# A change to a kernel

A Trainium2 kernel in Tile for eight cores. Each change is traced through the code before it is run; then its result is given, and at the end why.

## The inputs

From the reference program:

~~~python
D_MODEL = 1024
BATCH = 1
SEQ = 512
DEPTH = 1
CHUNK = 64
CONV_WIDTH = 31
CONV_DIM = D_MODEL
RWKV_DIM = D_MODEL
RWKV_HEAD = 64
RWKV_HEADS = RWKV_DIM // RWKV_HEAD
DECAY_LORA = 64
AAA_LORA = 64
GATE_LORA = 128
D_FF = 4 * D_MODEL
N_BRANCH = 2
RMS_EPS = 1e-6
LN_EPS = 1e-5
GN_EPS = 64e-5
RWKV_COLS = 3 * RWKV_DIM + DECAY_LORA + AAA_LORA + GATE_LORA
IN_COLS = 2 * CONV_DIM + RWKV_COLS + N_BRANCH * D_MODEL
kernel_name = 'hybrid_conformer_rwkv7_adaln_block'
_first_inputs = setup_float32
_narrow_inputs = setup_float32
~~~

The reference program's inputs, by name, type and shape, before any split over the cores:

~~~text
x: bfloat16 [1, 512, 1024]
c: bfloat16 [1, 1024]
w_ada: bfloat16 [1, 1024, 6144]
b_ada: bfloat16 [1, 6144]
g_norm1: bfloat16 [1, 1024]
w_in: bfloat16 [1, 1024, 7424]
conv_w: bfloat16 [1, 31, 1024]
conv_b: bfloat16 [1, 1024]
conv_ln_g: bfloat16 [1, 1024]
conv_ln_b: bfloat16 [1, 1024]
w_conv_pw: bfloat16 [1, 1024, 1024]
b_conv_pw: bfloat16 [1, 1024]
rwkv_mix: bfloat16 [1, 3328]
rwkv_w0: bfloat16 [1, 1024]
rwkv_w2: bfloat16 [1, 64, 1024]
rwkv_a0: bfloat16 [1, 1024]
rwkv_a2: bfloat16 [1, 64, 1024]
rwkv_g2: bfloat16 [1, 128, 1024]
rwkv_k_k: bfloat16 [1, 1024]
rwkv_k_a: bfloat16 [1, 1024]
rwkv_r_k: bfloat16 [1, 16, 64]
rwkv_gn_g: bfloat16 [1, 1024]
rwkv_gn_b: bfloat16 [1, 1024]
w_rwkv_o: bfloat16 [1, 1024, 1024]
w_out: bfloat16 [1, 1024, 1024]
g_norm2: bfloat16 [1, 1024]
w_ff1: bfloat16 [1, 1024, 4096]
w_ff2: bfloat16 [1, 4096, 1024]
g_final: bfloat16 [1024]
~~~

## The kernel

This version passes the check below. Parts that the changes do not touch are left out, as marked.

~~~python
import contextlib
import math
import numpy as np
import ml_dtypes
from concourse import mybir
import concourse.bass as bass
from concourse.libnrt import PhysicalAddress, get_dma_mask_from_physical, logical_to_physical_core_id
BF = mybir.dt.bfloat16
F32 = mybir.dt.float32
ACT = mybir.ActivationFunctionType
ALU = mybir.AluOpType
GROUPS = [list(range(8))]
A_DEC = math.exp(-0.5)
def input_shard_spec():
    ax = ("core_a", "core_b", "hbm")
    return {
        "conv_w": (None, None, ax),
        "conv_b": (None, ax),
        "rwkv_w0": (None, ax),
        "rwkv_w2": (None, None, ax),
        "rwkv_a0": (None, ax),
        "rwkv_a2": (None, None, ax),
        "rwkv_g2": (None, None, ax),
        "rwkv_k_k": (None, ax),
        "rwkv_k_a": (None, ax),
        "rwkv_r_k": (None, ax, None),
        "rwkv_gn_g": (None, ax),
        "rwkv_gn_b": (None, ax),
        "w_ff1": (None, None, ax),
        "w_ff2": (None, ax, None),
    }
def _consts():
    p = np.arange(128)[:, None]
    f64 = np.arange(64)[None, :]
    pp = p % 64
    su = (pp < f64).astype(np.float32)
    incl = (pp <= f64).astype(np.float32)
    sl = (pp > f64).astype(np.float32)
    b16 = (pp // 16 == f64 // 16).astype(np.float32)
    b32 = (pp // 32 == f64 // 32).astype(np.float32)
    f128 = np.arange(128)[None, :]
    ident = (p == f128).astype(np.float32)
    bo = (p // 64 == f128 // 64).astype(np.float32)
    tau = np.arange(65)[None, :]
    cu = (pp < tau).astype(np.float32) - (pp < 32).astype(np.float32)
    cum2 = np.concatenate([cu * (p // 64 == q) for q in range(2)], 1)
    parts = {
        "ident": ident,
        "bo": bo,
        "cen": ident - bo / 64.0,
        "sel": (p // 64 == np.arange(2)[None, :]).astype(np.float32),
        "sel64": (p // 64 == np.arange(2)[None, :]).astype(np.float32) / 64.0,
        "quadsum": (p % 32 == f128 % 32).astype(np.float32),
        "cum": cum2,
        "su": su,
        "incl": incl,
        "mDT": su * b16,
        "mE32T": su * b32 * (1 - b16),
        "mE64T": su * (1 - b32),
        "mD": sl * b16,
        "i64": (pp == f64).astype(np.float32),
    }
    off, cols, arrs = {}, 0, []
    for k, v in parts.items():
        off[k] = (cols, v.shape[1])
        cols += v.shape[1]
        arrs.append(v)
    return off, np.concatenate(arrs, 1).astype(ml_dtypes.bfloat16)
def kernel(tc, ins, outs):
    E = mybir.EngineType
    with tc.sbuf_pool(name="sb", bufs=1) as sb, tc.psum_pool(name="ps", bufs=1) as psp:
        stages = _body(tc, ins, outs, sb, psp)
        full, base = {E.PE, E.SP, E.Activation, E.DVE}, {E.PE, E.SP}
        anchors = []
        for engines in (full, full, full, full, full, {E.Pool, E.DVE, E.SP, E.Activation}):
            with contextlib.ExitStack() as es:
                if engines:
                    es.enter_context(tc.manual_schedule(engines=engines))
                for i in anchors:
                    es.enter_context(tc.issue_after(i.ins))
                anchors = next(stages, None) or []
def _body(tc, ins, outs, sb, psp):
    from concourse.kernels.custom_comms import mesh
    nc = tc.nc
    ins = {k: v[:] for k, v in ins.items()}
    out = outs[0]
    off, carr = _consts()
    cdram = nc.inline_tensor(carr, name="kconsts")
    V, S, G, PE, SP = nc.vector, nc.scalar, nc.gpsimd, nc.tensor, nc.sync
    SYNC = mybir.DependencyInfo(mybir.DependencyClass.Sync, mybir.DependencyReason.DATA)
    I32 = mybir.dt.int32
    cnt = [0]
    def T(shape, dt=BF, name=None, tag=None, bufs=None):
        if tag is None:
            return sb.tile(shape, dt, name=name)
        return sb.tile(shape, dt, name=name, tag=tag, bufs=bufs or 1)
    def P(tag, shape, dt=F32, bufs=None):
        cnt[0] += 1
        return psp.tile(shape, dt, tag=tag, name=f"{tag}{cnt[0]}", bufs=bufs)
    def PA(shape, dt=F32):
        return P("A", shape, dt, bufs=3)
    def PB(shape, dt=F32):
        return P("B", shape, dt, bufs=5)
    def gate(dma, after):
        tc.add_manual_dep(dma.ins, after.ins.name, SYNC, reason="gate")
        return dma
    RK = 0.375 ** 0.5
    def rsq(va, y, t):
        for _ in rsq_steps(va, y, t):
            pass
    def rsq_steps(va, y, t, yo=None):
        V.tensor_scalar(y.bitcast(I32), va.bitcast(I32), -0.5, 1594420397.0, ALU.mult, ALU.add)
        yield
        V.tensor_tensor(t, y, y, ALU.mult)
        yield
        V.tensor_tensor(t, t, va, ALU.mult)
        yield
        V.scalar_tensor_tensor(t, t, -2.0431732493, t, ALU.add, ALU.mult)
        yield
        V.scalar_tensor_tensor(y if yo is None else yo, t, 1.8761839244, y, ALU.add, ALU.mult)
        yield
    x_t = T([128, 4, 1024], BF, "x_t", "s_x")
    def ldx(eng, a):
        eng.dma_start(out=x_t[:, a, :], in_=ins["x"][0][a * 128:(a + 1) * 128, :])
    crow = T([8, 128], BF, "crow")
    idt = T([128, 128], BF, "idt")
    K = T([128, carr.shape[1]], BF, "K")
    wrm = T([128, 1], F32, "wrm")
    V.memset(wrm[:], 0.0)
    S.activation(wrm[:], wrm[:], ACT.Exp)
    ldx(SP, 0)
    SP.dma_start(out=crow[:], in_=ins["c"][0].rearrange("(r f) -> r f", f=128))
    SP.dma_start(out=idt[:], in_=cdram[:, 0:128])
    ldx(SP, 2)
    ldx(S, 1)
    ldx(S, 3)
    pidS = SP.partition_id()
    xo = T([128, 1024], BF, "xo")
    SP.dma_start(out=xo[0:64, :], in_=ins["x"][0][bass.ds(pidS * 64, 64), :])
    ada1 = T([128, 8, 256], BF, "ada1", "s_ada1")
    SP.dma_start(out=ada1[:], in_=ins["w_ada"][0][:, bass.ds(pidS * 256, 256)].rearrange("(k p) c -> p k c", p=128))
    wt = {}
    t = T([128, 8, 256], BF, "w_lora", "s_lora")
    SP.dma_start(out=t[:], in_=ins["w_in"][0][:, 5120:5376].rearrange("(k p) c -> p k c", p=128))
    wt["wa"], wt["g"] = t[:, :, 0:128], t[:, :, 128:256]
    ident = idt[:]
    def C(name, n=None):
        o, w = off[name]
        v = K[:, o:o + w]
        if n is not None:
            v = v.unsqueeze(1).to_broadcast([128, n, w])
        return v
    ones = T([128, 512], BF, "ones")
    V.memset(ones[:], 1.0)
    R1 = T([12, 128], BF, "R1")
    SP.dma_start(out=R1[0:3, :], in_=ins["rwkv_mix"][0, 0:3072].rearrange("(r f) -> r f", f=1024)[:, bass.ds(pidS * 128, 128)])
    SP.dma_start(out=R1[3:5, :], in_=ins["rwkv_mix"][0, 3072:3328].rearrange("(r f) -> r f", f=128))
    w2a2 = T([128, 128], BF, "w2a2")
    SP.dma_start(out=w2a2[0:64, :], in_=ins["rwkv_w2"][0])
    SP.dma_start(out=w2a2[64:128, :], in_=ins["rwkv_a2"][0])
    R2 = T([96, 128], BF, "R2")
    Rc = T([32, 128], BF, "Rc")
    V.memset(Rc[:], 0.0)
    V.memset(xo[64:128, :], 0.0)
    R3 = T([128, 128], BF, "R3")
    V.memset(R3[:], 0.0)
    cw = ins["conv_w"][0]
    g2 = T([128, 128], BF, "g2")
    G.dma_start(out=R2[0:48, :], in_=ins["b_ada"][0].rearrange("(r f) -> r f", f=128))
    G.dma_start(out=R2[48:56, :], in_=ins["g_norm1"][0].rearrange("(r f) -> r f", f=128))
    w0r = T([64, 128], BF, "w0r")
    V.memset(w0r[:], 0.0)
    for i, nm in enumerate(["rwkv_a0", "rwkv_k_k", "rwkv_k_a"]):
        G.dma_start(out=R1[5 + i:6 + i, :], in_=ins[nm])
    G.dma_start(out=w0r[0:1, :], in_=ins["rwkv_w0"])
    G.dma_start(out=R1[8:9, :], in_=ins["rwkv_r_k"].rearrange("a h j -> a (h j)"))
    G.dma_start(out=R1[9:10, :], in_=ins["rwkv_gn_g"])
    G.dma_start(out=R1[10:11, :], in_=ins["rwkv_gn_b"])
    G.dma_start(out=R1[11:12, :], in_=ins["conv_b"])
    ss1 = T([128, 5], F32, "ss1")
    V.memset(ss1[:], 1024.0)
    sqd = T([128, 2, 1024], BF, "sqd", "s_dg")
    def sq_act(a):
        S.activation(sqd[:, 0, :], x_t[:, a, :], ACT.Square, accum_out=ss1[:, a:a + 1])
    sq_act(0)
    sq_act(3)
    V.scalar_tensor_tensor(sqd[:, 1, :], x_t[:, 1, :], 1.0, x_t[:, 1, :], ALU.mult, ALU.mult, accum_out=ss1[:, 1:2])
    pc = PA([128, 8], BF)
    PE.transpose(pc[:], crow[:], idt[0:8, 0:8])
    ccol = T([128, 8], F32, "ccol")
    ce = T([128, 8], F32, "ce")
    sc = T([128, 8], BF, "sc")
    V.tensor_copy(ccol[:], pc[:])
    V.tensor_scalar(ce[:], ccol[:], -1.0, 80.0, ALU.mult, ALU.min)
    S.activation(ce[:], ce[:], ACT.Exp)
    V.tensor_scalar(ce[:], ce[:], 1.0, None, ALU.add)
    V.reciprocal(ce[:], ce[:])
    V.scalar_tensor_tensor(sqd[0:64, 1, :], xo[0:64, :], 1.0, xo[0:64, :], ALU.mult, ALU.mult, accum_out=ss1[0:64, 4:5])
    V.tensor_tensor(sc[:], ccol[:], ce[:], ALU.mult)
    sq_act(2)
    S.dma_start(out=Rc[0:15, :].rearrange("j (two c) -> j two c", two=2), in_=cw[0:30, 0:64].rearrange("(j two) c -> j two c", two=2))
    S.dma_start(out=Rc[15:16, 0:64], in_=cw[30:31, 0:64])
    S.dma_start(out=Rc[16:31, 64:128], in_=cw[0:30, 64:128].rearrange("(j two) c -> j two c", two=2)[:, 0, :])
    S.dma_start(out=Rc[16:31, 0:64], in_=cw[0:30, 64:128].rearrange("(j two) c -> j two c", two=2)[:, 1, :])
    S.dma_start(out=Rc[31:32, 64:128], in_=cw[30:31, 64:128])
    va1 = T([128, 5], F32, "va1")
    rs1 = T([128, 5], F32, "rs1")
    tn1 = T([128, 5], F32, "tn1")
    V.tensor_scalar(va1[:], ss1[:], RK / 1024, RK * 1e-6, ALU.mult, ALU.add)
    rsq(va1[:], rs1[:], tn1[:])
    def warm(n):
        pw = PB([128, 512])
        for _ in range(n):
            PE.matmul(pw[:], lhsT=ones[:, 0:128], rhs=ones[:], start=True, stop=True)
    warm(7)
    pm = PA([128, 2])
    for q in range(2):
        for k in range(8):
            PE.matmul(pm[:, q:q + 1], lhsT=ada1[:, k, q * 128:(q + 1) * 128], rhs=sc[:, k:k + 1], start=k == 0, stop=k == 7)
    mod1 = T([128, 2], F32, "mod1")
    i_mod1 = V.tensor_copy(mod1[:], pm[:])
    mg1 = T([128, 8, 2], F32, "mg1")
    mesh.tile_mesh_allgather_device(tc, mg1[:], mod1[:], "R p f -> S p R f", replica_groups=GROUPS)
    p2 = PA([128, 56], BF)
    PE.transpose(p2[:], R2[0:56, :], idt[0:56, 0:56])
    warm(2)
    col2 = T([128, 96], F32, "col2")
    wgrp = [T([128, 4, 8, 128], BF, f"wg{i}", f"s_w{i}") for i in range(2)]
    wslot = {"k": (0, 0), "r": (0, 1), "v": (0, 2), "za": (0, 3), "zb": (1, 0), "gc": (1, 1), "gr": (1, 2)}
    def load_w(name, off_c):
        g_, i_ = wslot[name]
        t = wgrp[g_][:, i_]
        src = ins["w_in"][0][:, bass.ds(pidS * 128 + off_c, 128)]
        wt[name] = t
        return SP.dma_start(out=t, in_=src.rearrange("(k p) c -> p k c", p=128))
    gate(load_w("k", 3072), i_mod1)
    dgr = T([128, 4, 128], BF, "dgr")
    dgo = T([64, 64], BF, "dgo")
    V.tensor_scalar(dgo[:], idt[0:64, 0:64], rs1[0:64, 4:5], None, ALU.mult)
    for a in range(4):
        V.tensor_scalar(dgr[:, a, :], ident, rs1[:, a:a + 1], None, ALU.mult)
    V.tensor_copy(col2[:, 0:56], p2[:])
    pho = [PA([128, 4, 64]) for _ in range(2)]
    for k in range(8):
        PE.matmul(pho[k // 4][:, k % 4, :], lhsT=xo[0:64, k * 128:(k + 1) * 128], rhs=dgo[:], start=True, stop=True)
    pxs = {}
    def trx(k):
        pxs[k] = PB([128, 512])
        for a in range(4):
            PE.matmul(pxs[k][:, a * 128:(a + 1) * 128], lhsT=x_t[:, a, k * 128:(k + 1) * 128], rhs=dgr[:, a, :], start=True, stop=True)
    trx(0)
    p1 = PA([128, 12], BF)
    PE.transpose(p1[:], R1[:], idt[0:12, 0:12])
# ... lines 254 to 261 left out
    ho = T([128, 8, 64], BF, "ho", "b14")
    def mod_evac(e, dst, src, k):
        if e:
            S.activation(dst, src, ACT.Identity, bias=md[:, k:k + 1], scale=s1[:, k:k + 1])
        else:
            V.tensor_scalar(dst, src, s1[:, k:k + 1], md[:, k:k + 1], ALU.mult, ALU.add)
    for k in range(8):
        mod_evac(k // 4, ho[:, k, :], pho[k // 4][:, k % 4, :], k)
# ... lines 270 to 274 left out
    KORD = list(range(8))
    def hev(k):
        mod_evac(k % 2 or k == 6, hT[:, k, :], pxs[k][:], k)
# ... lines 278 to 287 left out
    lall = T([128, 2, 8, 64], BF, "lall", "s_l")
    mesh.tile_mesh_allgather_device(tc, lall[:], lo[:], "R p a f -> S p a R f", replica_groups=GROUPS, stream="l")
    for k in range(2, 8):
        if k < 5:
# ... lines 292 to 299 left out
    gate(load_w("r", 2048), i_lo)
    SP.dma_start(out=K[:], in_=cdram[:])
    SP.dma_start(out=g2[:], in_=ins["rwkv_g2"][0])
    for nm, o_ in (("zb", 1024), ("za", 0), ("v", 4096), ("gc", 5376), ("gr", 6400)):
        i_ld = gate(load_w(nm, o_), i_lo)
# ... lines 305 to 310 left out
    def fill(n):
        while n > 0 and queue:
            kind, f = queue.pop(0)
            f()
            if kind:
                n -= kind
    def drain():
        while queue and queue[0][0] == 0:
            queue.pop(0)[1]()
    def need(key):
        while key not in st:
            assert queue, key
            kind, f = queue.pop(0)
            f()
    def pmm(p, name, k):
        kk = KORD[k]
        PE.matmul(p[:], lhsT=wt[name][:, kk, :], rhs=hT[:, kk, :], start=k == 0, stop=k == 7)
    def proj(name, alloc=PB):
        p = alloc([128, 512])
        for k in range(8):
            pmm(p, name, k)
        return p
    def sm_a(name, p, u):
        S.activation(u[:], p[:], ACT.Copy, scale=omix[name])
    def sm_b(name, p, u):
        V.scalar_tensor_tensor(u[:, 1:512], p[:, 0:511], mixc[name], u[:, 1:512], ALU.mult, ALU.add)
    def shift_mix(name, p):
        u = T([128, 512], BF, "u_" + name, {"wa": "b10", "g": "b11"}.get(name))
        sm_a(name, p, u)
        sm_b(name, p, u)
        return u
    st = {}
    def q_proj(name):
        def mk(k):
            def f():
                if k == 0:
                    st["p" + name] = PA([128, 512])
                pmm(st["p" + name], name, k)
            return f
        for k in range(8):
            queue.append((1, mk(k)))
    def q_op(f):
        queue.append((0, f))
# ... lines 354 to 356 left out
    def o_sma(nm, u):
        def f():
            sm_a(nm, st["p" + nm], u)
            st["u_" + nm] = 1
        return f
    def o_tz():
        S.activation(tz[:], st["pzb"][:], ACT.Tanh, scale=0.5)
# ... lines 364 to 409 left out
    Em = T([128, 8, 64], BF, "Em")
    nh_ = [slice(0, 4), slice(4, 8)]
    for i in range(2):
        S.activation(Ep[:, nh_[i], :], pcc[i][:], ACT.Exp, scale=-A_DEC)
        S.activation(Em[:, nh_[i], :], pcc[i][:, :, 1:65], ACT.Exp, scale=A_DEC)
    def tok_bcast(p, src, blocks):
        for b in blocks:
            for h in range(2):
                PE.matmul(p[h * 64:h * 64 + 64, (b - blocks[0]) * 128:(b - blocks[0] + 1) * 128], lhsT=src[:, b, h:h + 1].to_broadcast([128, 64]), rhs=ident, start=True, stop=True)
# ... lines 419 to 421 left out
    AR = T([128, 2, 8, 64], BF, "AR")
    def c3(t_):
        return t_[:].rearrange("p (n t) -> p n t", t=64)
# ... lines 425 to 447 left out
    for i, nm in enumerate(["g_norm2", "conv_ln_g", "conv_ln_b", "b_conv_pw"]):
        SP.dma_start(out=R3[8 * i:8 + 8 * i, :], in_=ins[nm][0].rearrange("(r f) -> r f", f=128))
    SP.dma_start(out=R3[32:40, :], in_=ins["g_final"].rearrange("(r f) -> r f", f=128))
    hist = [i_ld]
    def paced(dma):
        if len(hist) >= 3:
            gate(dma, hist[-3])
        hist.append(dma)
# ... lines 456 to 459 left out
    def load_big(nm):
        t = T([128, 8, 1024], BF, nm, "s_pw" if nm == "w_conv_pw" else None)
        for q_ in range(3 if nm == "w_out" else 4):
            paced(SP.dma_start(out=t[:, q_ * 2:q_ * 2 + 2, :], in_=ins[nm][0][q_ * 256:(q_ + 1) * 256, :].rearrange("(k p) c -> p k c", p=128)))
        big[nm] = t
    load_big("w_conv_pw")
    ada2 = T([128, 8, 512], BF, "ada2", "s_ada2")
    for q_ in range(2):
        paced(SP.dma_start(out=ada2[:, q_ * 4:q_ * 4 + 4, :], in_=ins["w_ada"][0][q_ * 512:(q_ + 1) * 512, bass.ds(pidS * 512 + 2048, 512)].rearrange("(k p) c -> p k c", p=128)))
    load_big("w_rwkv_o")
    load_big("w_out")
    def blk(n):
        return n // 2, (n % 2) * 64
    RA = [PB([128, 4, 64]) for h in range(2)]
    Lp = [PB([128, 4, 64]) for h in range(2)]
    HS = [slice(0, 64), slice(64, 128)]
    def hn(f):
        for n in range(8):
            b, o = blk(n)
            for h in range(2):
                f(h, n, b, o, HS[h])
# ... lines 481 to 493 left out
    for nm, lst in (("mE32T", ET32), ("mE64T", ET64)):
        for h in range(2):
            t = T([128, 4, 64], BF, f"{nm}{h}")
            G.tensor_tensor(t[:], Lr[h][:], C(nm, 4), ALU.mult)
            lst.append(t)
    def smm(dst, l, r, eye=None, add=None):
        for b in range(4):
            for o in (0, 64):
                if add is not None:
                    PE.matmul(dst[o:o + 64, b, :], lhsT=i64t[o:o + 64, :], rhs=add[o:o + 64, b, :], start=True, stop=False)
                    PE.matmul(dst[o:o + 64, b, :], lhsT=l[o:o + 64, b, :], rhs=r[o:o + 64, b, :], start=False, stop=True)
                    continue
                if eye is not None:
                    PE.matmul(dst[o:o + 64, b, :], lhsT=eye[o:o + 64, b, :], rhs=i64t[o:o + 64, :], start=True, stop=False)
                PE.matmul(dst[o:o + 64, b, :], lhsT=l[o:o + 64, b, :], rhs=r[o:o + 64, b, :], start=eye is None, stop=True)
    def evac(e, dst, src):
        return V.tensor_copy(dst, src) if e == 0 else S.copy(dst, src)
    step = [0]
    def hop(copies, adds, between=None, bal=False, split=False):
        step[0] += 1
        res, pend = [], []
        for h in range(2):
# ... lines 516 to 521 left out
            if as_:
                pa2 = PB([128, len(as_), 4, 64])
                for j, (l, r, z) in enumerate(as_):
                    smm(pa2[:, j], l, r, add=z if split and h else None)
            out_ = []
            if cs:
                t = T([128, len(cs), 4, 64], BF, f"ic{step[0]}_{h}", f"ic{h}", 3)
                evac(h if bal else 1, t[:], pc_[:])
                out_ += [t[:, j] for j in range(len(cs))]
            if as_:
# ... lines 532 to 542 left out
    AV = T([128, 4, 2, 128], BF, "AV")
# ... lines 544 to 550 left out
    def aux_AV():
        pt = PB([128, 4, 128], BF)
        for b in range(4):
            PE.transpose(pt[:, b, :], AR[:, 0, 2 * b:2 * b + 2, :].rearrange("p a t -> p (a t)"), ident)
        S.copy(AV[:, :, :, 0:64], pt[:].rearrange("p b (h j) -> p b h j", h=2))
    def aux_T(dst, src):
        pt = PB([128, 4, 128], BF)
        for b in range(4):
            PE.transpose(pt[:, b, :], src[:, b * 128:(b + 1) * 128], ident)
        S.copy(dst[:], pt[:])
    def aux_vT():
        pt = PB([128, 4, 128])
        for b in range(4):
            PE.matmul(pt[:, b, :], lhsT=u_v[:, b * 128:(b + 1) * 128], rhs=C("cen"), start=True, stop=True)
        S.copy(vT[:], pt[:])
    def aux_KM():
        ts = [PB([128, 4, 128]) for h in range(2)]
        hn(lambda h, n, b, o, hs: PE.matmul(ts[h][o:o + 64, b, :], lhsT=kh[hs, n * 64:n * 64 + 64], rhs=AR[hs, :, n, :], start=True, stop=True))
        mk = K[:, off["su"][0]:off["su"][0] + 128].unsqueeze(1).to_broadcast([128, 4, 128])
        for h in range(2):
            KM[h] = T([128, 4, 128], BF, f"KM{h}")
        V.tensor_tensor(KM[0][:], ts[0][:], mk, ALU.mult)
        S.copy(KM[1][:], ts[1][:])
        for c0, c1 in ((0, 64), (64, 128)):
            G.tensor_tensor(KM[1][:, :, c0:c1], KM[1][:, :, c0:c1], mk[:, :, c0:c1], ALU.mult)
    def aux_LM():
        ts = [PB([128, 4, 64]) for h in range(2)]
        hn(lambda h, n, b, o, hs: PE.matmul(ts[h][o:o + 64, b, :], lhsT=bh[hs, n * 64:n * 64 + 64], rhs=AR[hs, 1, n, :], start=True, stop=True))
        for h in range(2):
            LMr[h] = T([128, 4, 64], BF, f"LM{h}")
            V.tensor_tensor(LMr[h][:], ts[h][:], C("incl", 4), ALU.mult)
    def aux_pl():
        pl = PB([128, 4, 2, 64])
        for h in range(2):
            for n in range(8):
                b, o = blk(n)
                PE.matmul(pl[o:o + 64, b, h, :], lhsT=KM[h][o:o + 64, b, 0:64], rhs=vT[o:o + 64, b, h * 64:h * 64 + 64], start=True, stop=True)
        V.tensor_copy(AV[:, 0:2, :, 64:128], pl[:, 0:2])
        S.copy(AV[:, 2:4, :, 64:128], pl[:, 2:4])
    Zp = [T([128, 544], BF, f"zp{i}") for i in range(2)]
    for i in range(2):
        lo, hi = (0, 64) if i == 0 else (64, 0)
        G.memset(Zp[i][lo:lo + 64, 0:30], 0.0)
        G.memset(Zp[i][lo:lo + 64, 542:544], 0.0)
# ... lines 595 to 600 left out
    def o_zc0():
        V.tensor_scalar(tz[:], tz[:], 0.5, 0.5, ALU.mult, ALU.add)
        V.tensor_tensor(Zp[0][0:64, 30:542], st["pza"][0:64, :], tz[0:64, :], ALU.mult)
    def o_zc1():
        V.tensor_tensor(Zp[1][64:128, 30:542], st["pza"][64:128, :], tz[64:128, :], ALU.mult)
    def o_zs():
        V.tensor_copy(Zp[0][64:128, 0:542], Zp[0][0:64, 1:543])
        S.copy(Zp[1][0:64, 0:542], Zp[1][64:128, 1:543])
    def q_conv(j0, j1):
        def mk(j):
            def f():
                if j == 0:
                    st["pcv"] = PA([128, 512])
                for i in range(2):
                    PE.matmul(st["pcv"][i * 64:i * 64 + 64, :], lhsT=dg[:, i, j, :], rhs=Zp[i][:, 2 * j:2 * j + 512], start=j == 0, stop=j == 15)
            return f
        for j in range(j0, j1):
            queue.append((1, mk(j)))
    def o_cv():
        st["snz"] = S.activation(snz, st["pcv"][:].rearrange("p (d t) -> p d t", t=64), ACT.Identity, bias=c_cb)
        mesh.tile_mesh_alltoall_device(tc, rcz, snz, replica_groups=GROUPS, stream="z")
        gate(SP.dma_start(out=big["w_out"][:, 6:8, :], in_=ins["w_out"][0][768:1024, :].rearrange("(k p) c -> p k c", p=128)), st["snz"])
        st["z"] = 1
    tts = {}
    def o_gate(i, nm):
        def f():
            tt = T([128, 512], BF, "t_" + nm)
            S.activation(tt[:], st["p" + nm][:], ACT.Tanh, scale=0.5)
            tts[nm] = tt
        return f
    def o_gate2(i, nm):
        def f():
            st["sng"] = V.tensor_scalar(sng[:, :, i, :], tts[nm][:].rearrange("p (d t) -> p d t", t=64), 0.5, 0.5, ALU.mult, ALU.add)
            if i == 1:
                mesh.tile_mesh_alltoall_device(tc, rcg.rearrange("p r a t -> p r (a t)"), sng.rearrange("p r a t -> p r (a t)"), replica_groups=GROUPS, stream="g")
        return f
    u_g = T([128, 512], BF, "u_g", "b11")
# ... lines 638 to 644 left out
    def o_g1():
        G.tensor_scalar(u_g[:], g_raw, omix["g"], None, ALU.mult)
        V.scalar_tensor_tensor(u_g[:, 1:512], g_raw[:, 0:511], mixc["g"], u_g[:, 1:512], ALU.mult, ALU.add)
    def o_g2():
        S.activation(tg[:], u_g[:], ACT.Tanh, scale=0.5)
        G.tensor_scalar(tg[:], tg[:], 0.5, 0.5, ALU.mult, ALU.add)
    def o_g3():
        st["pgg"] = PA([128, 512])
        PE.matmul(st["pgg"][:], lhsT=g2[:], rhs=tg[:], start=True, stop=True)
        st["pbn"] = PA([128, 512])
        PE.matmul(st["pbn"][:], lhsT=brk[:], rhs=rk[:], start=True, stop=True)
    def o_g4():
        S.copy(gg[:], st["pgg"][:])
        S.activation(G1[:], st["pgg"][:], ACT.Copy, scale=gng)
        st["G1"] = 1
    def o_g5():
        S.copy(bon[:], st["pbn"][:])
        G.tensor_tensor(bon[:], bon[:], u_v[:], ALU.mult)
    def o_g6():
        S.activation(bon[:], bon[:], ACT.Identity, bias=gnb)
        G.tensor_tensor(B2[:], bon[:], gg[:], ALU.mult)
        st["B2"] = 1
    mod2 = T([128, 4], F32, "mod2")
    mg2 = T([128, 8, 4], F32, "mg2")
    def mod2_mm(q0, q1):
        pm2 = PB([128, q1 - q0])
        for q_ in range(q0, q1):
            for k in range(8):
                PE.matmul(pm2[:, q_ - q0:q_ - q0 + 1], lhsT=ada2[:, k, q_ * 128:(q_ + 1) * 128], rhs=sc[:, k:k + 1], start=k == 0, stop=k == 7)
        S.copy(mod2[:, q0:q1], pm2[:])
        if q1 == 4:
            mesh.tile_mesh_allgather_device(tc, mg2[:], mod2[:], "R p f -> S p R f", replica_groups=GROUPS, stream="m")
    colb = T([128, 24], BF, "colb")
    def o_p3():
        p3 = PA([128, 40])
        PE.matmul(p3[:], lhsT=R3[:], rhs=ident[:, 0:40], start=True, stop=True)
        S.copy(col2[:, 56:96], p3[:])
        S.copy(colb[:], p3[:, 8:32])
    xT = T([128, 8, 64], BF, "xT", "b1")
    def o_xT():
        pxo = PA([128, 8, 64])
        for k in range(8):
            PE.matmul(pxo[:, k, :], lhsT=xo[:, k * 128:(k + 1) * 128], rhs=ident[:, 0:64], start=True, stop=True)
        S.copy(xT[:], pxo[:])
# ... lines 689 to 697 left out
    def btw(n, *fs):
        def f():
            fill(n)
            for g_ in fs:
                g_()
        return f
    def zadd():
        for h in range(2):
            t = T([128, 4, 64], BF, f"Z1{h}")
            V.tensor_tensor(t[:], DT[h][:], C("i64", 4), ALU.add)
            Z.append(t)
    def u_rb():
        sm_b("r", st["pr"], u_r)
# ... lines 711 to 729 left out
    ZF = [zf[h][0] for h in range(2)]
    WU = []
# ... lines 732 to 743 left out
    Q = T([128, 8, 64], BF, "Q")
    Y1 = T([128, 8, 64], F32, "Y1")
    def pairs(f):
        for b in range(4):
            for par in range(2):
                for h in range(2):
                    f(par, slice(par * 64, par * 64 + 64), b, h, HS[h])
    tg_, th_ = [None, None], [None, None]
    for lst, par in ((tg_, 1), (th_, 1), (th_, 0), (tg_, 0)):
        lst[par] = PB([128, 4, 64])
    cht = PB([128, 8, 64])
    def gmm(par, os, b, h, hh):
        PE.matmul(tg_[par][hh, b, :], lhsT=WU[h][os, b, 0:64], rhs=bT[os, b, hh], start=True, stop=False)
        PE.matmul(tg_[par][hh, b, :], lhsT=i64t[os, :], rhs=i64t[os, :], start=False, stop=True)
    def hmm(par, os, b, h, hh):
        PE.matmul(th_[par][hh, b, :], lhsT=bT[os, b, hh], rhs=WU[h][os, b, 64:128], start=True, stop=False)
        PE.matmul(th_[par][hh, b, :], lhsT=kT[os, b, hh], rhs=vT[os, b, hh], start=False, stop=True)
    pairs(gmm)
    pairs(hmm)
    def hs_ev(par):
        return V.tensor_tensor(Hs[:, par::2, :], th_[par][:], dd[:, par::2].unsqueeze(2).to_broadcast([128, 4, 64]), ALU.mult)
    def gm_ev(par):
        for h in range(2):
            i_ = S.copy(Gm[par][HS[h], :, h, :], tg_[par][HS[h]])
        return i_
# ... lines 769 to 785 left out
    def gn_a(n0, n1, pv, b0):
        cs = slice(n0 * 64, n1 * 64)
        w = (n1 - n0) * 64
        pY = PB([128, w])
        for n in range(n0, n1):
            for h in range(2):
                hh = slice(h * 64, h * 64 + 64)
                PE.matmul(pY[hh, (n - n0) * 64:(n - n0) * 64 + 64], lhsT=St[hh, n, :], rhs=Q[hh, n, :], start=True, stop=True)
        V.tensor_tensor(d_[:, cs], pY[:], Y1f[:, cs], ALU.add)
        S.activation(dsq[:, cs], d_[:, cs], ACT.Square)
        def fin_():
            for b in range(n0 // 2, n1 // 2):
                PE.matmul(pv[:, b - b0, :], lhsT=dsq[:, b * 128:(b + 1) * 128], rhs=C("sel64"), start=True, stop=True)
        return fin_
    def gn_b(b0, b1, pv):
        s_ = slice(b0, b1)
        V.tensor_scalar(gv[:, s_], pv[:], RK, RK * 64e-5, ALU.mult, ALU.add)
        yield
        yield from rsq_steps(gv[:, s_], gy[:, s_], gt[:, s_], gb[:, s_])
    def gn_m(n0, n1):
        need("G1")
        cs = slice(n0 * 64, n1 * 64)
        V.tensor_tensor(dgm[:, cs], d_[:, cs], G1[:, cs], ALU.mult)
    def tokproj(w, act, o0, o1):
        p = PA([128, o1 - o0, 64])
        for o in range(o0, o1):
            for k in range(8):
                st["i_tp"] = PE.matmul(p[:, o - o0, :], lhsT=w[:, k, o * 128:(o + 1) * 128], rhs=act[:, k, :], start=k == 0, stop=k == 7)
        return p
    gps = {}
    def gn_bc(n0, n1):
        gps[n0] = PB([128, (n1 - n0) * 64])
        tok_bcast(gps[n0], gb, range(n0 // 2, n1 // 2))
    def gn_mul(n0, n1):
        cs = slice(n0 * 64, n1 * 64)
        V.tensor_tensor(dgm[:, cs], gps[n0][:], dgm[:, cs], ALU.mult)
    def gn_add(n0, n1):
        need("B2")
        cs = slice(n0 * 64, n1 * 64)
        return V.tensor_tensor(y2[:, cs], dgm[:, cs], B2[:, cs], ALU.add)
    def bc8(col, n=8):
        return col.unsqueeze(2).to_broadcast([128, n, 64])
    def bct(row, n=8):
        return row.unsqueeze(1).to_broadcast([128, n, 64])
# ... lines 830 to 833 left out
    def ln_a():
        need("z")
        pmn = PA([128, 64])
        for k in range(8):
            PE.matmul(pmn[:], lhsT=ones[:, 0:128], rhs=rcz[:, k, :], start=k == 0, stop=k == 7)
        st["mu"] = V.tensor_scalar(mu[:], pmn[:], 1.0 / 1024, None, ALU.mult)
        for q in (slice(0, 4), slice(4, 8)):
            G.tensor_tensor(dz[:, q], rcz[:, q], bct(mu[:], 4), ALU.subtract)
            S.activation(dzs[:, q], dz[:, q], ACT.Square)
    def ln_d():
        G.tensor_tensor(hzb[:, 0], dz[:], bc8(colb[:, 0:8]), ALU.mult)
# ... lines 845 to 849 left out
    def ln_b1():
        pvr = PB([128, 64])
        for k in range(8):
            PE.matmul(pvr[:], lhsT=ones[:, 0:128], rhs=dzs[:, k, :], start=k == 0, stop=k == 7)
        st["pvr"] = pvr
    def ln_b2():
# ... lines 856 to 858 left out
        xn, hz, tz2 = hzb[:, 0], hzb[:, 1], hzb[:, 2]
        hq = [slice(0, 4), slice(4, 8)]
        def ma(q):
            V.tensor_tensor(hz[:, q], xn[:, q], bct(yrb[:], 4), ALU.mult)
            if q.start == 0:
                yield
            V.tensor_tensor(hz[:, q], hz[:, q], bc8(colb[:, q.start + 8:q.stop + 8], 4), ALU.add)
            S.activation(tz2[:, q], hz[:, q], ACT.Tanh, scale=0.5)
# ... lines 867 to 872 left out
    def qmm(par, os, b, h, hh):
        PE.matmul(tq[par][hh, b, :], lhsT=WU[h][os, b, 0:64], rhs=LMr[h][os, b, :], start=True, stop=True)
# ... lines 875 to 877 left out
    def chain(n, split=False):
        if split:
            for h in range(2):
                PE.matmul(cht[HS[h], n, :], lhsT=Gm[n % 2][:, n // 2, h, :], rhs=St[:, n, :], start=True, stop=True)
        else:
            PE.matmul(cht[:, n, :], lhsT=Gm[n % 2][:, n // 2].rearrange("p h j -> p (h j)"), rhs=St[:, n, :], start=True, stop=True)
        return V.scalar_tensor_tensor(St[:, n + 1, :], cht[:, n, :], dd[:, n:n + 1], Hs[:, n, :], ALU.mult, ALU.add)
    def q_ev(par):
        V.tensor_tensor(Q[:, par::2, :], tq[par][:], AR[:, 1, par::2, :], ALU.add)
# ... lines 887 to 889 left out
    def ymm(par, os, b, h, hh):
        PE.matmul(ty[par][hh, b, :], lhsT=WU[h][os, b, 64:128], rhs=LMr[h][os, b, :], start=True, stop=False)
        PE.matmul(ty[par][hh, b, :], lhsT=vT[os, b, hh], rhs=KM[h][os, b, 64:128], start=False, stop=True)
# ... lines 893 to 950 left out
    next(lb)
    mesh.tile_mesh_alltoall_device(tc, y2r[:], y2s[:], replica_groups=GROUPS, stream="y")
    next(lb)
    next(lb)
    fill(100)
    mod2_mm(2, 4)
    o_gate2(0, "gc")()
    next(lb)
    next(lb)
    next(lb)
    o_gate2(1, "gr")()
    po = [tokproj(big["w_rwkv_o"], y2r, 4 * hf, 4 * hf + 4) for hf in range(2)]
    yc = T([128, 8, 64], BF, "yc")
    mt = T([128, 8, 64], BF, "mt", "b3")
    for i_zs in lb:
        pass
    for hf in range(2):
        os_ = slice(4 * hf, 4 * hf + 4)
        G.tensor_tensor(yc[:, os_], rcg[:, os_, 0, :], bc8(colb[:, 16 + 4 * hf:20 + 4 * hf], 4), ALU.mult)
        i_mt = V.tensor_tensor(mt[:, os_], po[hf][:], rcg[:, os_, 1, :], ALU.mult)
    G.tensor_tensor(md[:, 16:48], mg2[:].rearrange("p a b -> p (a b)"), col2[:, 16:48], ALU.add)
    gate1 = md[:, 16:24]
    s2 = T([128, 8], F32, "s2")
    G.tensor_scalar(s2[:], md[:, 32:40], 1.0, None, ALU.add)
    G.tensor_tensor(s2[:], s2[:], col2[:, 56:64], ALU.mult)
    g1s = T([128, 8], F32, "g1s")
    G.tensor_tensor(g1s[:], gate1, s2[:], ALU.mult)
    xTs = T([128, 8, 64], F32, "xTs", "f1")
    sh2b = T([128, 8], BF, "sh2b")
    G.tensor_copy(sh2b[:], md[:, 24:32])
    gfinb = T([128, 8], BF, "gfinb")
    G.tensor_copy(gfinb[:], col2[:, 88:96])
    yield [i_mt, st["i_tp"]]
    mrg = T([128, 8, 64], BF, "mrg", "b8")
    mu_ = T([128, 8, 64], BF, "mu_")
    ppw = [PB([128, 4, 64]) for hf in range(2)]
    for kq in range(2):
        for hf in range(2):
            for j in range(4):
                o = 4 * hf + j
                for k in range(4 * kq, 4 * kq + 4):
                    PE.matmul(ppw[hf][:, j, :], lhsT=big["w_conv_pw"][:, k, o * 128:(o + 1) * 128], rhs=zs[:, k, :], start=j == 0 and k == 0, stop=j == 3 and k == 7, skip_group_check=True)
    gfbc = T([128, 256], BF, "gfbc")
    for srcc, dst in ((gfinb, gfbc),):
        pb_ = PA([128, 2, 128])
        for j in range(2):
            for q in range(4):
                k = 2 * q + j
                PE.matmul(pb_[q * 32:q * 32 + 32, j, :], lhsT=srcc[:, k:k + 1].to_broadcast([128, 32]), rhs=ident, start=True, stop=True, tile_position=(0, q * 32))
        S.copy(dst[:], pb_[:].rearrange("p a b -> p (a b)"))
    half = [slice(0, 4), slice(4, 8)]
    def o_mu(hf):
        V.scalar_tensor_tensor(mu_[:, half[hf]], ppw[hf][:], 0.5, rcg[:, half[hf], 0, :], ALU.mult, ALU.mult)
    def o_add(dst, a_, b_, hf):
        V.tensor_tensor(dst[:, half[hf]], a_[:, half[hf]], b_[:, half[hf]], ALU.add)
    o_add(mt, mt, yc, 0)
    o_add(mt, mt, yc, 1)
    o_mu(0)
    o_add(mrg, mu_, mt, 0)
    o_mu(1)
    o_add(mrg, mu_, mt, 1)
    for os_ in half:
        V.tensor_tensor(xTs[:, os_], xT[:, os_], bc8(s2[:, os_], 4), ALU.mult)
    ff1 = T([128, 8, 512], BF, "ff1", "s_w0")
    for q_ in range(2):
        gate(SP.dma_start(out=ff1[:, q_ * 4:q_ * 4 + 4, :], in_=ins["w_ff1"][0][q_ * 512:(q_ + 1) * 512, :].rearrange("(k p) c -> p k c", p=128)), (st["snz"], st["sng"])[q_])
    ff2 = T([128, 4, 1024], BF, "ff2", "s_w1")
    for q_ in range(2):
        gate(SP.dma_start(out=ff2[:, q_ * 2:q_ * 2 + 2, :], in_=ins["w_ff2"][0][q_ * 256:(q_ + 1) * 256, :].rearrange("(k p) c -> p k c", p=128)), i_zs)
    x1 = T([128, 8, 64], F32, "x1", "f0")
    sq2 = T([128, 8, 64], BF, "sq2", "b4")
    HP = [(0, 2), (2, 4), (4, 8)]
    h2 = T([128, 8, 64], BF, "h2")
    hall_ = T([128, 8 * 512], BF, "hall", "s_xs")
    hall = [hall_[:, 512 * a_:512 * b_].rearrange("p (s k t) -> p s k t", s=8, t=64) for a_, b_ in HP]
    pout = [PB([128, b_ - a_, 64]) for a_, b_ in HP]
    oslot = [(i, o - a_, o == b_ - 1) for i, (a_, b_) in enumerate(HP) for o in range(a_, b_)]
    def out_mm(o0, o1, kh_):
        for o in range(o0, o1):
            for k in range(4 * kh_, 4 * kh_ + 4):
                i, j, e = oslot[o]
                PE.matmul(pout[i][:, j, :], lhsT=big["w_out"][:, k, o * 128:(o + 1) * 128], rhs=mrg[:, k, :], start=j == 0 and k == 0, stop=e and k == 7, skip_group_check=True)
    out_mm(0, 5, 0)
    for i, (o0, o1) in enumerate(HP):
        if i == 2:
            out_mm(5, 8, 0)
        out_mm(o0, o1, 1)
        for o in range(o0, o1):
            V.scalar_tensor_tensor(h2[:, o, :], pout[i][:, oslot[o][1], :], g1s[:, o:o + 1], xTs[:, o, :], ALU.mult, ALU.add)
        mesh.tile_mesh_allgather_device(tc, hall[i].rearrange("p s k t -> p s (k t)"), h2[:, o0:o1].rearrange("p k t -> p (k t)"), "R p f -> S p R f", replica_groups=GROUPS, stream=f"h{i}")
    for i, (o0, o1) in enumerate(HP):
        for o in range(o0, o1):
            i_x1 = V.scalar_tensor_tensor(x1[:, o, :], pout[i][:, oslot[o][1], :], gate1[:, o:o + 1], xT[:, o, :], ALU.mult, ALU.add)
    for hf in range(2):
        os_ = slice(4 * hf, 4 * hf + 4)
        S.activation(sq2[:, os_], x1[:, os_], ACT.Square)
    pfb = PA([128, 4])
    for f in range(4):
        for k in range(8):
            PE.matmul(pfb[:, f:f + 1], lhsT=ff1[:, k, f * 128:(f + 1) * 128], rhs=sh2b[:, k:k + 1], start=k == 0, stop=k == 7)
    fb = T([128, 4], F32, "fb")
    V.tensor_copy(fb[:], pfb[:])
    hr = T([128, 2, 4, 512], BF, "hr", "s_ada2")
    hid, rl = hr[:, 0], hr[:, 1]
    fz = T([128, 2, 512], F32, "fz", "s_ada1")
    r2a = T([128, 8, 64], F32, "r2a", "s_l")
    r2f = r2a[:].rearrange("p a b -> p (a b)")
    hsf = T([128, 128], F32, "hsf")
    x1t = T([128, 512], BF, "x1t", "b2")
    pf4 = [PB([128, 8, 64]) for _ in range(4)]
    for i, (k0, k1) in enumerate(HP):
        for f in range(4):
            for k in range(k0, k1):
                i_mm = PE.matmul(pf4[f][:], lhsT=ff1[:, k, f * 128:(f + 1) * 128], rhs=hall[i][:, :, k - k0, :], start=k == 0, stop=k == 7)
            if i == 1 and f == 0:
                ps2 = PA([128, 64])
                for k in range(8):
                    PE.matmul(ps2[:], lhsT=ones[:, 0:128], rhs=sq2[:, k, :], start=k == 0, stop=k == 7)
                x1b = T([128, 8, 64], BF, "x1b", "b6")
                S.copy(x1b[:], x1[:])
                v2 = T([128, 64], F32, "v2")
                r2 = T([128, 64], F32, "r2")
                t2 = T([128, 64], F32, "t2")
                V.tensor_scalar(v2[:], ps2[:], RK / 1024, RK * 1e-6, ALU.mult, ALU.add)
                rsq(v2[:], r2[:], t2[:])
                mesh.tile_mesh_allgather_device(tc, r2a[:], r2[:], "R p f -> S p R f", replica_groups=GROUPS, stream="r")
                px1 = PB([128, 2, 2, 128], BF)
                for hv in range(2):
                    for j in range(2):
                        for q in range(4):
                            PE.transpose(px1[q * 32:q * 32 + 32, hv, j, :], x1b[:, 2 * q + j, hv * 32:hv * 32 + 32], ident, tile_position=(0, q * 32))
                gate(V.tensor_copy(hsf[:], C("quadsum")), i_x1)
                i_x1t = V.tensor_copy(x1t[:], px1[:].rearrange("p h a b -> p (h a b)"))
            if i == 2:
                V.tensor_tensor(fz[:, f % 2], pf4[f][:].rearrange("p a b -> p (a b)"), r2f, ALU.mult)
                S.activation(rl[:, f, :], fz[:, f % 2], ACT.Relu, bias=fb[:, f:f + 1])
                if f:
                    V.tensor_tensor(hid[:, f - 1, :], rl[:, f - 1, :], rl[:, f - 1, :], ALU.mult)
    V.tensor_tensor(hid[:, 3, :], rl[:, 3, :], rl[:, 3, :], ALU.mult)
    PIECES = [(0, 256), (256, 128), (384, 128)]
    fs = T([128, 8 * 512], BF, "fs_", "s_hT")
    fr = T([128, 8 * 512], BF, "fr_", "s_pw")
    ss3 = T([128, 3], F32, "ss3")
    sq3 = T([128, 512], BF, "sq3", "b5")
    def pv_(t_, c0, w):
        return t_[:, 8 * c0:8 * (c0 + w)].rearrange("p (d c) -> p d c", d=8)
    def ff2_mm(p, h, b, f):
        PE.matmul(p[:], lhsT=ff2[:, f, b * 128:(b + 1) * 128], rhs=hid[:, f, :].rearrange("p (d h t) -> p h d t", d=8, h=2)[:, h], start=f == 0, stop=f == 3)
    def ff2_out(e, dst, src, b):
        g_ = md[:, 40 + b:41 + b]
        if e:
            S.activation(dst, src, ACT.Copy, scale=g_)
        else:
            V.tensor_scalar(dst, src, g_, None, ALU.mult)
    of = T([128, 2, 256], BF, "of", "b6")
    fin = T([128, 2, 8, 256], BF, "fin", "s_x")
    fo = T([128, 2, 8, 256], BF, "fo", "s_xs")
    r3 = [T([128, 1], F32, f"r3{h}") for h in range(2)]
    v3 = [T([128, 1], F32, f"v3{h}") for h in range(2)]
    r3a = [T([128, 8], F32, f"r3a{h}") for h in range(2)]
    nh = T([128, 1], F32, "nh")
    G.memset(nh[:], -0.5)
    gate(G.memset(fin[:], 0.0), i_x1t)
    for h in range(2):
        G.memset(r3a[h][:], 0.0)
    def reduce_piece(pi):
        c0, w = PIECES[pi]
        h, c = c0 // 256, c0 % 256
        n = w // 128
        p = PA([128, n, 128])
        for q in range(4):
            PE.matmul(p[q * 32:q * 32 + 32], lhsT=ident[:, q * 32:q * 32 + 32], rhs=x1t[:, c0:c0 + w].rearrange("p (a b) -> p a b", a=n), start=True, stop=False, tile_position=(0, q * 32), skip_group_check=True)
        for r in range(8):
            for j in range(n):
                for q in range(4):
                    b = n * q + j
                    PE.matmul(p[q * 32:q * 32 + 32, j, :], lhsT=pv_(fr, c0, w)[:, r, b * 32:b * 32 + 32], rhs=ident, start=False, stop=r == 7, tile_position=(0, q * 32), skip_group_check=True)
        pf_ = p[:].rearrange("p a b -> p (a b)")
        i_sq = S.activation(sq3[:, c0:c0 + w], pf_, ACT.Square, accum_out=ss3[:, pi:pi + 1])
        V.tensor_tensor(of[:, h, c:c + w], pf_, gfbc[:, c:c + w], ALU.mult)
        return i_sq
    def a2a(pi):
        c0, w = PIECES[pi]
        mesh.tile_mesh_alltoall_device(tc, pv_(fr, c0, w), pv_(fs, c0, w), replica_groups=GROUPS, stream=f"f{pi}")
    def ff2_half(h):
        if h == 0:
            dst = pv_(fs, 0, 256)
            ps8 = [(PA if i < 3 else PB)([128, 8, 32]) for i in range(6)]
            for f in range(4):
                for b in range(6):
                    ff2_mm(ps8[b], 0, b, f)
            for b in range(8):
                if b >= 6:
                    ps8.append(PB([128, 8, 32]))
                    for f in range(4):
                        ff2_mm(ps8[b], 0, b, f)
                ff2_out(b % 2, dst[:, :, b * 32:b * 32 + 32], ps8[b][:], b)
            a2a(0)
            return
        for j in range(2):
            dst = pv_(fs, 256 + 128 * j, 128)
            for q in range(4):
                p = PB([128, 8, 32])
                for f in range(4):
                    ff2_mm(p, 1, 2 * q + j, f)
                if q < 3:
                    ff2_out(q % 2, dst[:, :, q * 32:q * 32 + 32], p[:], 2 * q + j)
                else:
                    for e in range(2):
                        ds_ = slice(4 * e, 4 * e + 4)
                        ff2_out(e, dst[:, ds_, q * 32:q * 32 + 32], p[:, ds_], 2 * q + j)
            a2a(1 + j)
    def norm(h, pis):
        pf = PB([128, 1])
        for pi in pis:
            PE.matmul(pf[:], lhsT=hsf[:], rhs=ss3[:, pi:pi + 1], start=pi == pis[0], stop=pi == pis[-1])
        return V.tensor_scalar(v3[h][:], pf[:], 1 / 1024, 1e-6, ALU.mult, ALU.add)
    ff2_half(0)
    ff2_half(1)
    reduce_piece(0)
    norm(0, [0])
    reduce_piece(1)
    i_sq = reduce_piece(2)
    yield [i_sq, norm(1, [1, 2])]
    with tc.collective(replica_groups=GROUPS, shared_outs=[fin[:, 0], fin[:, 1], r3a[0][:], r3a[1][:]], sems=3, stream="gather") as tcc:
        for arm in tc.SwitchCoreId([mybir.EngineType.Pool], n=128):
            rank = arm.logical % 8
            first = arm.logical - rank
            root = PhysicalAddress.from_phys(logical_to_physical_core_id(first, arm.node_id_4, trn_type="TRN2"))
            mask = get_dma_mask_from_physical(arm.pa.phys, root.phys)
            eng = [e for e in range(16) if mask >> e & 1][:8]
            for h in range(2):
                kw = dict(remote_sem=tcc.sems[h], local_sem=tcc.sems[2], pid=root.pnc, routing_id=root.rid, dma_engine_mask=sum(1 << e for e in eng))
                tcc.remote_dma(fin[:, h, rank, :], of[:, h, :], **kw)
                G.tensor_tensor(r3[h][:], v3[h][:], nh[:], ALU.pow)
                tcc.remote_dma(r3a[h][:, rank:rank + 1], r3[h][:], **kw)
            tcc.wait_inc(tcc.sems[2], 32, acquire_for_writing=[of[:], r3[0][:], r3[1][:]], block_collective=True)
            if rank == 0:
                for h in range(2):
                    tcc.wait_inc(tcc.sems[h], 128, acquire=[fin[:, h], r3a[h][:]])
    outv = out[0].rearrange("(s h t) (q c) -> s h q t c", t=32, h=2, q=4)
    stores = []
    for h, groups in ((0, ((0, 2), (2, 5), (5, 8))), (1, ((0, 4), (4, 8)))):
        for ra, rb in groups:
            for r in range(ra, rb):
                if r in (1, 4, 7):
                    S.activation(fo[:, h, r, :], fin[:, h, r, :], ACT.Copy, scale=r3a[h][:, r:r + 1])
                else:
                    V.tensor_scalar(fo[:, h, r, :], fin[:, h, r, :], r3a[h][:, r:r + 1], None, ALU.mult)
            stores.append((h, ra, rb))
    with tc.If(pidS == 0):
        for h, ra, rb in stores:
            for r in range(ra, rb):
                SP.dma_start(out=outv[r, h], in_=fo[:, h, r, :])
~~~

## The check

Each version is built for the chip and then run in the instruction-level simulator with its race detector on. The run must end, and the outputs must be finite and agree with the reference within bounds. A version can fail by a data race, a semaphore race, a deadlock, NaN or inf, wrong values, a read of memory that it has not written, or a refusal by the build. The simulator fills memory that was never written with NaN and refuses most reads of bytes that still belong to an earlier tile. Tile gives a tile its slot at its first write; tiles of one tag take their slots in the order in which the code first writes them, while other ready work may be reordered; a deadlock over slots is found when the kernel is built.

## Change 1, to the kernel above

~~~diff
--- before.py
+++ after.py
@@ -50,7 +50,7 @@
         "cen": ident - bo / 64.0,
         "sel": (p // 64 == np.arange(2)[None, :]).astype(np.float32),
         "sel64": (p // 64 == np.arange(2)[None, :]).astype(np.float32) / 64.0,
-        "quadsum": (p % 32 == f128 % 32).astype(np.float32),
+        "quadsum": (p % 32 == f128 // 4).astype(np.float32),
         "cum": cum2,
         "su": su,
         "incl": incl,
@@ -1153,12 +1153,7 @@
                 p = PB([128, 8, 32])
                 for f in range(4):
                     ff2_mm(p, 1, 2 * q + j, f)
-                if q < 3:
-                    ff2_out(q % 2, dst[:, :, q * 32:q * 32 + 32], p[:], 2 * q + j)
-                else:
-                    for e in range(2):
-                        ds_ = slice(4 * e, 4 * e + 4)
-                        ff2_out(e, dst[:, ds_, q * 32:q * 32 + 32], p[:, ds_], 2 * q + j)
+                ff2_out(q % 2, dst[:, :, q * 32:q * 32 + 32], p[:], 2 * q + j)
             a2a(1 + j)
     def norm(h, pis):
         pf = PB([128, 1])
@@ -1168,8 +1163,8 @@
     ff2_half(0)
     ff2_half(1)
     reduce_piece(0)
+    reduce_piece(1)
     norm(0, [0])
-    reduce_piece(1)
     i_sq = reduce_piece(2)
     yield [i_sq, norm(1, [1, 2])]
     with tc.collective(replica_groups=GROUPS, shared_outs=[fin[:, 0], fin[:, 1], r3a[0][:], r3a[1][:]], sems=3, stream="gather") as tcc:
@@ -1181,14 +1176,14 @@
             eng = [e for e in range(16) if mask >> e & 1][:8]
             for h in range(2):
                 kw = dict(remote_sem=tcc.sems[h], local_sem=tcc.sems[2], pid=root.pnc, routing_id=root.rid, dma_engine_mask=sum(1 << e for e in eng))
-                tcc.remote_dma(fin[:, h, rank, :], of[:, h, :], **kw)
+                tcc.remote_dma_fused([bass.RemoteDMATransfer(dma_engine_mask=1 << e, pieces=[([of[q * 32 + u * 16:q * 32 + u * 16 + 16, h, :]], [bass.Dst(fin[u * 64 + q:u * 64 + 64:4, h, rank, :], rid=root.rid, pnc=root.pnc, write_sem=tcc.sems[h].sem)])], forms=[bass.DmaForm("plain")]) for e, (q, u) in zip(eng, [(q, u) for q in range(4) for u in range(2)])])
                 G.tensor_tensor(r3[h][:], v3[h][:], nh[:], ALU.pow)
                 tcc.remote_dma(r3a[h][:, rank:rank + 1], r3[h][:], **kw)
             tcc.wait_inc(tcc.sems[2], 32, acquire_for_writing=[of[:], r3[0][:], r3[1][:]], block_collective=True)
             if rank == 0:
                 for h in range(2):
                     tcc.wait_inc(tcc.sems[h], 128, acquire=[fin[:, h], r3a[h][:]])
-    outv = out[0].rearrange("(s h t) (q c) -> s h q t c", t=32, h=2, q=4)
+    outv = out[0].rearrange("(s h t) (q c) -> (t q) h s c", t=32, h=2, q=4)
     stores = []
     for h, groups in ((0, ((0, 2), (2, 5), (5, 8))), (1, ((0, 4), (4, 8)))):
         for ra, rb in groups:
@@ -1200,5 +1195,4 @@
             stores.append((h, ra, rb))
     with tc.If(pidS == 0):
         for h, ra, rb in stores:
-            for r in range(ra, rb):
-                SP.dma_start(out=outv[r, h], in_=fo[:, h, r, :])
+            SP.dma_start(out=outv[:, h, ra:rb, :], in_=fo[:, h, ra:rb, :])
~~~

### Trace

1. The diff, in order.
 - `quadsum` changes from `p % 32 == f128 % 32` to `p % 32 == f128 // 4`. It is copied to `hsf`, which is the lhsT in `norm`.
 - The `q < 3` split in `ff2_half(1)` becomes one `ff2_out`. This touches PSUM tag B and `fs`.
 - `norm(0, [0])` moves behind `reduce_piece(1)`. This touches `ss3`, `v3[0]` and tags A and B.
 - The `fin` send becomes `remote_dma_fused` with eight one-engine transfers. It names `tcc.sems[h].sem`. The waits are unchanged.
 - `outv` is rearranged to `(t q) h s c`.
 - The stores become one DMA per group instead of one per rank.

2. Does the new partition order agree everywhere? In `of`, partition is q*32+t, because `reduce_piece` writes `p[q * 32:q * 32 + 32]`. The send takes `of[q*32+u*16 : +16]` to `fin[u*64+q : u*64+64 : 4]`.
 - First transfer, q=0 u=0: of 0..15 goes to fin 0,4,..,60.
 - Middle, q=1 u=1: of 48..63 goes to fin 65,69,..,125.
 - Last, q=3 u=1: of 112..127 goes to fin 67,71,..,127.
 Each slice has 16 rows. With t = u*16+t', the destination is u*64+q+4t' = 4t+q. The eight slices cover 128 partitions once each, so no byte is named twice.

3. Do the row scales follow this order? `norm` computes the sum over p of quadsum[p, m]*ss3[p]. Output m now sums every p with p % 32 == m // 4. For m=4t+q this is the four quarters of token t. Row m=127 takes p=31,63,95,127, which is t=31. `r3` is therefore in the 4t+q order, matching `fin`, and `r3a` is sent without reordering. `gfbc` multiplies `of` before the send, still in the q*32+t order in which `gfbc` was built. The values are 0 and 1, exact in bf16. This agrees.

4. Does the output view agree? In `(t q)`, t has stride 1024 and q has stride 256 with four values, so the pair merges to one stride of 256 over 128 rows. Partition 4t+q lands at token t, columns q*256 onward. `outv[:, h, ra:rb, :]` has shape [128, rb-ra, 256], the same as `fo[:, h, ra:rb, :]`. For h=0 the groups are 0..1, 2..4 and 5..7; for h=1 they are 0..3 and 4..7. Every rank is stored once. Dim 0 of the SBUF side is the partition dim, as the Trainium skill's DMA page requires.

5. Is the whole-tile evacuation sound? `p` is [128, 8, 32] float32, 1 KiB, inside one bank. For q=3 the destination is columns 96..127 of all eight d blocks, the same bytes as the two removed halves wrote. The engine is q % 2 = 1, ScalarE, with `scale=g_`. No semaphore was written by hand there, and `a2a(1 + j)` still follows all four q. Closed.

6. Does moving `norm(0, [0])` leave anything unwritten? It reads `ss3` column 0, which `reduce_piece(0)` writes through `accum_out`. That still comes before it. `v3[0]` is written on VectorE before `norm(1, [1, 2])`. Tag A has three slots for the three pieces, as before, and each B tile of `norm` is read by its own `tensor_scalar`. Tile orders these by data. Closed.

7. How many arrivals does the receiver count? In the old text each `remote_dma` has a mask of eight engines, since `eng` ends in `[:8]`. Eight ranks times two sends per h times eight engines is 128, equal to `tcc.wait_inc(tcc.sems[h], 128, ...)`. In the new text each transfer has `dma_engine_mask=1 << e` and `write_sem=tcc.sems[h].sem`. With one increment for each one-engine transfer this is eight per rank and h, plus eight from the `r3a` send. The total is 8 * (8 + 8) = 128. Remote count agrees.

8. How many completions does the sender count? In the old text `local_sem=tcc.sems[2]` is in `kw`, and both sends take `**kw`. Two halves times two sends times eight engines is 32, matching `tcc.wait_inc(tcc.sems[2], 32, ...)`.
 In the new text the fused call takes only the list of transfers. Neither the `RemoteDMATransfer`, the `Dst` nor the `DmaForm` names `tcc.sems[2]`, and `**kw` is not passed. The only semaphore in the call is `tcc.sems[h].sem`, which is the arrival semaphore at the root.
 - After h=0: the `r3a` send gives 8.
 - After h=1: the second `r3a` send gives 16.
 - Nothing further increments it, since the loop is over and `sems=3` has no other user of index 2.
 The wait asks for 32 and meets 16.

9. Could another line supply the missing 16? `G.tensor_tensor(r3[h][:], ...)` has no increment on that semaphore. Arrivals from other ranks go to `sems[0]` and `sems[1]`. A fused call has no printed argument from which it could learn that index 2 is the local counter, and the Trainium skill does not say that such a call counts locally by itself. On the printed lines every rank, root included, stays at this wait on Pool. It carries `block_collective=True`, so the root does not go on to its 128 waits, and the reads of `fin` by `fo` do not start.

10. Remaining place: `zip(eng, ...)` pairs eight engines with eight (q, u). The inner `e` is local to the comprehension. `of` and `fin` rows are 256 bf16, 512 bytes, contiguous. The source has 16 partitions against 16 in the destination. Nothing is found here.

11. Weighing. Layout, scales, stores and arrival counts agree. The local completion count does not: the fused send drops `local_sem` while the wait for 32 stays, so 16 is all it can reach, on every schedule and every core. A refusal by the build for the missing local semaphore is the lesser alternative. The forecast is that instructions wait for ever.

Verdict before the run: it deadlocks (chance of passing: 14 in 100).

### Result

The version deadlocked.

~~~text
concourse.bass_interp.DeadlockException: Deadlock detected!
 Core 2 deadlocked waiting for Sem123 (Activation_88), sem=94 is_ge 100 in instruction I-6038
 Core 2 deadlocked waiting for Sem106 (collective_5_88), sem=16 is_ge 144 in instruction I-6003
~~~

## Trying a fix

Step 8 found it: `sems[2]` misses 16 of 32, so Pool holds. Core 2's printed lines likely follow: `collective_5_88` is 128 short (16 of 144) because the join never pads `sems[h]`; `Activation_88` lacks the six `fo` activations (94 of 100). The fused send must name `local_sem`.

~~~diff
--- before.py
+++ after.py
@@ -1177,5 +1177,5 @@
             for h in range(2):
                 kw = dict(remote_sem=tcc.sems[h], local_sem=tcc.sems[2], pid=root.pnc, routing_id=root.rid, dma_engine_mask=sum(1 << e for e in eng))
-                tcc.remote_dma_fused([bass.RemoteDMATransfer(dma_engine_mask=1 << e, pieces=[([of[q * 32 + u * 16:q * 32 + u * 16 + 16, h, :]], [bass.Dst(fin[u * 64 + q:u * 64 + 64:4, h, rank, :], rid=root.rid, pnc=root.pnc, write_sem=tcc.sems[h].sem)])], forms=[bass.DmaForm("plain")]) for e, (q, u) in zip(eng, [(q, u) for q in range(4) for u in range(2)])])
+                tcc.remote_dma_fused([bass.RemoteDMATransfer(dma_engine_mask=1 << e, pieces=[([of[q * 32 + u * 16:q * 32 + u * 16 + 16, h, :]], [bass.Dst(fin[u * 64 + q:u * 64 + 64:4, h, rank, :], rid=root.rid, pnc=root.pnc, write_sem=tcc.sems[h].sem)])], forms=[bass.DmaForm("plain")]) for e, (q, u) in zip(eng, [(q, u) for q in range(4) for u in range(2)])], local_sem=tcc.sems[2])
                 G.tensor_tensor(r3[h][:], v3[h][:], nh[:], ALU.pow)
                 tcc.remote_dma(r3a[h][:, rank:rank + 1], r3[h][:], **kw)
~~~

Each half then adds eight completions from the fused call and eight from the `r3a` send, so `sems[2]` reaches 32 and Pool passes its wait. The arrival total stays 128 and no space is added. The risk is the call itself: its signature is not printed, so the keyword may be refused, or a transfer may count by another number than one. A pass is more likely than not. Chance of passing: 68 in 100.

The patched version passed the check.

The pass confirms that the fused call accepts `local_sem=tcc.sems[2]` and that the wait for 32 is then met. It does not prove the readings of 144 and 100, which rest partly on left-out lines. The patch cures the fault, adds no order beyond what the kernel had before the change, and gives up nothing of the change; the patched version was not run on a chip.

## Why change 1 failed

The deciding rule: `wait_inc` by default only declares a count and holds no engine, but with `block_collective=True` it runs as a Pool wait. An unmet count there keeps Pool from the join of the arms, which would pad `sems[h]` on the other ranks up to the root's 128. Before the change both sends took `**kw`, which carried `local_sem=tcc.sems[2]`. A chip executing the unmet wait would hang too (not run).

The trace in hindsight. The forecast was right. Step 8 decided it, and step 9 added that the blocking wait holds Pool. Step 9 was wrong to treat the root's two 128 calls as waits that Pool runs: they only declare the count, and the reads of `fin` by `fo` wait for it themselves, so the hold on Pool does not by itself show that those reads never start on the root. The message prints waits that are 128 short (16 of 144) and 6 short (94 of 100), not the 16 short that step 8 counted, so it does not show the Pool wait itself. Step 7 assumed one arrival for each one-engine transfer, and step 9 assumed that the fused call counts nothing locally unless told; both were guesses about the call. The patched version differs only in `local_sem=tcc.sems[2]` and passes, which supports the first, and the second only as far as `sems[2]` goes. It leaves the new layout, stores, scales and reordered `norm` of steps 2 to 6 in place, so those doubts close for the simulator.

To carry over. When a send is replaced by another call, list every semaphore that the old arguments fed, local as well as remote, and recount each wait that stays, above all one with `block_collective=True`.
